# A change to a kernel

A Trainium2 kernel in Tile for eight cores. Each change is traced through the code before it is run; then its result is given, and at the end why.

## The inputs

From the reference program:

~~~python
D_MODEL = 4096
BATCH = 1
SEQ = 256
DEPTH = 1
HEAD_DIM = 128
N_HEADS = D_MODEL // HEAD_DIM
N_HEADS_A = N_HEADS // 2
N_HEADS_B = N_HEADS - N_HEADS_A
D_A = N_HEADS_A * HEAD_DIM
D_B = N_HEADS_B * HEAD_DIM
D_MIX = D_A + D_B
DILATED_PATTERNS = ((128, 1), (512, 4), (2048, 16))
Q_BLOCK = 128
NSA_KV_HEADS = 2
NSA_GROUP = N_HEADS_B // NSA_KV_HEADS
D_KV_B = NSA_KV_HEADS * HEAD_DIM
CMP_BLOCK = 32
CMP_STRIDE = 16
CMP_HIDDEN = 2 * HEAD_DIM
SLC_BLOCK = 64
SLC_TOP = 16
SLC_LOCAL = 2
WIN_B = 512
NORM_EPS = 1e-6
kernel_name = 'hybrid_dilated_nsa_block'
_drawn_inputs = setup_float32
def setup_float32(seed: int = 0) -> dict:
    key = jax.random.key(0)
    ks = jax.random.split(key, 14)
    d_in = sum(_in_widths())
    f = CMP_BLOCK * HEAD_DIM
    nrm = jax.random.normal
    return {
        'x': nrm(ks[0], (BATCH, SEQ, D_MODEL), jnp.float32),
        'norm_g': 1.0 + 0.02 * nrm(ks[1], (DEPTH, D_MODEL), jnp.float32),
        'w_in': nrm(ks[2], (DEPTH, D_MODEL, d_in), jnp.float32) * D_MODEL ** -0.5,
        'cmp_k_pe': 0.1 * nrm(ks[3], (DEPTH, CMP_BLOCK, HEAD_DIM), jnp.float32),
        'cmp_k_w1': nrm(ks[4], (DEPTH, f, CMP_HIDDEN), jnp.float32) * f ** -0.5,
        'cmp_k_w2': nrm(ks[5], (DEPTH, CMP_HIDDEN, HEAD_DIM), jnp.float32) * CMP_HIDDEN ** -0.5,
        'cmp_v_pe': 0.1 * nrm(ks[6], (DEPTH, CMP_BLOCK, HEAD_DIM), jnp.float32),
        'cmp_v_w1': nrm(ks[7], (DEPTH, f, CMP_HIDDEN), jnp.float32) * f ** -0.5,
        'cmp_v_w2': nrm(ks[8], (DEPTH, CMP_HIDDEN, HEAD_DIM), jnp.float32) * CMP_HIDDEN ** -0.5,
        'out_g_a': 1.0 + 0.02 * nrm(ks[9], (DEPTH, D_A), jnp.float32),
        'out_g_b': 1.0 + 0.02 * nrm(ks[10], (DEPTH, D_B), jnp.float32),
        'w_out': nrm(ks[11], (DEPTH, D_MIX, D_MODEL), jnp.float32) * D_MIX ** -0.5,
        'final_g': 1.0 + 0.02 * nrm(ks[12], (D_MODEL,), jnp.float32),
    }
def setup_float32(seed=0):
    import zlib
    import numpy as np
    out = dict(_drawn_inputs(seed))
    spreads = {}
    factors = {'norm_g': 3.205,
     'cmp_k_pe': 8.0,
     'out_g_a': 30.867,
     'out_g_b': 32.096,
     'final_g': 8.297,
     'cmp_v_pe': 5.465}
    for name, (base, spread) in spreads.items():
        noise = np.random.default_rng([zlib.crc32(name.encode()), seed]).standard_normal(out[name].shape)
        drawn = base * np.exp(spread * noise) if base else spread * noise
        out[name] = jnp.asarray(drawn.astype(out[name].dtype))
    for name, factor in factors.items():
        out[name] = (out[name] * factor).astype(out[name].dtype)
    return out
def setup_inputs():
    return {k: jnp.asarray(v).astype(jnp.bfloat16) for k, v in setup_float32(0).items()}
~~~

## The kernel

This version passes the check below.

~~~python
import math
import numpy as np
import concourse.bass as bass
from concourse import mybir
from concourse.libnrt import PhysicalAddress, get_dma_mask_from_physical, logical_to_physical_core_id
F32 = mybir.dt.float32
BF16 = mybir.dt.bfloat16
ALU = mybir.AluOpType
ACT = mybir.ActivationFunctionType
AX = mybir.AxisListType
ET = mybir.EngineType
NEG = -1.0e30
EPS = 1e-6
QA, KA, VA, ZA, QB, KV, ZB, GB = 0, 2048, 4096, 6144, 8192, 10240, 11776, 13824
CORES = ("core_a", "core_b", "hbm")
def input_shard_spec():
    return {
        "x": (None, None, CORES),
        "norm_g": (None, CORES),
        "cmp_k_pe": (None, CORES, None),
        "cmp_k_w1": (None, CORES, None),
        "cmp_v_pe": (None, CORES, None),
        "cmp_v_w1": (None, CORES, None),
        "out_g_a": (None, CORES),
        "out_g_b": (None, CORES),
        "w_out": (None, None, CORES),
        "final_g": (CORES,),
    }
def _slopes():
    sl = (2.0 ** (-8.0 * np.arange(1, 17) / 16)).astype(np.float32).reshape(8, 1, 2)
    return np.ascontiguousarray(np.broadcast_to(sl, (8, 128, 2)))
def kernel(tc, ins, outs):
    nc = tc.nc
    x, w_in, w_out, out = ins["x"], ins["w_in"], ins["w_out"], outs[0]
    sl_np = _slopes()
    sl_d = nc.inline_tensor(sl_np, name="slope_const")
    pe_, dve, act, pool, sp = nc.tensor, nc.vector, nc.scalar, nc.gpsimd, nc.sync
    groups = [list(range(8))]
    with (
        tc.sbuf_pool(name="sb", bufs=1) as sb,
        tc.sbuf_pool(name="wp", bufs=33) as wp,
        tc.sbuf_pool(name="tmp", bufs=3) as tp,
        tc.psum_pool(name="ps", bufs=8) as pp,
        tc.manual_schedule(),
    ):
        def bank(dt=F32):
            t = pp.tile([128, 512 if dt == F32 else 1024], dt, name="bank", tag="bank")
            return t
        xn = sb.tile([128, 2, 512], BF16, name="xn")
        ng = sb.tile([128, 4], BF16, name="ng")
        x_s = [sb.tile([128, 130 if p == 3 else 128], F32, name=f"x_s{p}") for p in range(4)]
        x_all = [sb.tile([128, 8, 130 if p == 3 else 128], F32, name=f"x_all{p}") for p in range(4)]
        idf = sb.tile([128, 128], F32, name="idf")
        idb = sb.tile([128, 128], BF16, name="idb")
        onesb = sb.tile([128, 128], BF16, name="onesb")
        rows = sb.tile([128, 128], BF16, name="rows")
        hg = sb.tile([128, 4, 128], BF16, name="hg")
        pc = sb.tile([128, 4, 128], BF16, name="pc")
        cols = sb.tile([128, 12], F32, name="cols")
        mA = sb.tile([128, 384], F32, name="mA")
        mC = sb.tile([128, 2, 15], F32, name="mC")
        cend = sb.tile([128, 2, 15], F32, name="cend")
        rvis = sb.tile([128, 2], F32, name="rvis")
        slp = sb.tile([128, 2], F32, name="slp")
        jrow = sb.tile([128, 384], F32, name="jrow")
        mB = sb.tile([128, 384], F32, name="mB")
        biasA = sb.tile([128, 2, 384], F32, name="biasA")
        biasB = sb.tile([128, 2, 384], F32, name="biasB")
        biasC = sb.tile([128, 2, 30], F32, name="biasC")
        warm = sb.tile([128, 512], BF16, name="warm")
        rr = sb.tile([128, 2], F32, name="rr")
        mhalf = sb.tile([128, 2], F32, name="mhalf")
        R = sb.tile([128, 256], F32, name="R")
        gates = sb.tile([128, 2, 6], F32, name="gates")
        w1 = sb.tile([128, 2, 4, 256], BF16, name="w1")
        w2 = sb.tile([128, 2, 2, 128], BF16, name="w2")
        gfr = sb.tile([128, 512], BF16, name="gfr")
        gfin = sb.tile([128, 512], BF16, name="gfin")
        gin = sb.tile([128, 4, 48], BF16, name="gin")
        g_s = sb.tile([128, 8, 12], F32, name="g_s")
        g_all = sb.tile([128, 8, 12], F32, name="g_all")
        kv_s = sb.tile([128, 2, 192], BF16, name="kv_s")
        kv_all = sb.tile([128, 2, 1536], BF16, name="kv_all")
        kvg = sb.tile([128, 2, 4, 128], BF16, name="kvg")
        kwT = sb.tile([128, 2, 256], BF16, name="kwT")
        cT = sb.tile([128, 2, 2, 272], BF16, name="cT")
        rl = sb.tile([128, 2, 4, 30], BF16, name="rl")
        h_s = sb.tile([128, 120], F32, name="h_s")
        h_all = sb.tile([128, 8, 120], F32, name="h_all")
        kcmpT = sb.tile([128, 15], BF16, name="kcmpT")
        vcmp = sb.tile([128, 128], BF16, name="vcmp")
        qbT = sb.tile([128, 2, 256], BF16, name="qbT")
        qaT = sb.tile([128, 2, 256], BF16, name="qaT")
        kaT = sb.tile([128, 2, 256], BF16, name="kaT")
        va = sb.tile([128, 2, 256], BF16, name="va")
        I32 = mybir.dt.int32
        cntA, dist, dmod = biasA[:, 1, :], biasA[:, 0, :].bitcast(I32), biasB[:].bitcast(I32)
        oT = sb.tile([128, 2, 256], F32, name="oT")
        hitA = oT[:].rearrange("p a c -> p (a c)")[:, 0:384]
        y_s = [sb.tile([128, 130], F32, name=f"y_s{i}") for i in range(4)]
        y_all = [sb.tile([128, 8, 130], F32, name=f"y_all{i}") for i in range(4)]
        rab = sb.tile([128, 2, 2], F32, name="rab")
        tmpo = sb.tile([128, 2, 512], F32, name="tmpo")
        ss_s = [sb.tile([128, 2 + i], F32, name=f"ss_s{i}") for i in range(2)]
        ss_all = [sb.tile([128, 8, 2 + i], F32, name=f"ss_all{i}") for i in range(2)]
        u_all = [sb.tile([128, 8, 128], F32, name=f"u_all{i}") for i in range(4)]
        shared = [t[:] for t in x_all] + [kv_all[:], h_all[:], g_all[:]] + [t[:] for t in y_all] + [t[:] for t in u_all] + [t[:] for t in ss_all]
        with tc.collective(replica_groups=groups, shared_outs=shared, sems=15) as cc:
            dve.memset(warm[:], 0.0)
            dve.memset(rows[:], 0.0)
            pool.memset(idf[:], 1.0)
            pool.affine_select(out=idf[:], in_=idf[:], pattern=[[-1, 128]], compare_op=ALU.is_equal,
                               fill=0.0, base=0, channel_multiplier=1)
            pool.tensor_copy(idb[:], idf[:])
            def after(inst, first, reason):
                tc.add_manual_dep(
                    inst.ins, first.ins.name,
                    mybir.DependencyInfo(mybir.DependencyClass.Sync, mybir.DependencyReason.DATA),
                    reason=reason)
            last = []
            DEPTH = 4
            def dma(out_ap, in_ap, paced=True):
                d = sp.dma_start(out=out_ap, in_=in_ap)
                if paced:
                    if len(last) >= DEPTH:
                        after(d, last[-DEPTH], "pace")
                    last.append(d)
                return d
            def kslice(t, i):
                return t.rearrange("(r q p) c -> q p r c", q=4, p=128)[i // 2, :, 4 * (i % 2):4 * (i % 2) + 4, :]
            def wtile():
                return wp.tile([128, 4, 262], BF16, name="wc", tag="wc")
            def wload(c0, i):
                t = wtile()
                dma(t[:, :, 0:256], kslice(w_in[0, :, bass.ds(c0, 256)], i))
                return t
            apid = act.partition_id()
            sp.dma_start(out=xn[:, :, 0:128], in_=x[0, :, 0:128].rearrange("(t p) c -> p t c", p=128))
            sp.dma_start(out=ng[:], in_=ins["norm_g"][0, :].rearrange("(k p) -> p k", p=128))
            sp.dma_start(out=xn[:, :, 128:512], in_=x[0, :, 128:512].rearrange("(t p) c -> p t c", p=128))
            pid = sp.partition_id()
            vpid = dve.partition_id()
            first = {ET.SP: sp.snap((8 - pid) >> 3)}
            vhalf = nc.s_assert_within(vpid >> 2, 0, 1, skip_runtime_bounds_check_because="core index is below 8")
            p512 = sp.snap(pid * 512)
            p256 = sp.snap(pid * 256)
            p192 = sp.snap(pid * 192 + (KV - 64))
            wA = [[wtile()], [], [], []]
            last.append(act.dma_start(out=wA[0][0][:, :, 0:256],
                                      in_=kslice(w_in[0, :, bass.ds(act.snap(apid * 256 + VA), 256)], 0)))
            qb0 = wtile()
            act.dma_start(out=qb0[:, 0:2, 0:256],
                          in_=kslice(w_in[0, :, bass.ds(act.snap(apid * 256 + QB), 256)], 0)[:, 0:2, :])
            row_loads = [(rows[0:2, :], ins["out_g_a"][0, :].rearrange("(k p) -> k p", p=128)),
                         (rows[2:4, :], ins["out_g_b"][0, :].rearrange("(k p) -> k p", p=128)),
                         (rows[4:8, :], ins["cmp_k_pe"][0, :, :]), (rows[8:12, :], ins["cmp_v_pe"][0, :, :])]
            wbank = bank()
            def warmup(n):
                for _ in range(n):
                    pe_.matmul(wbank[:], warm[:, 0:128], warm[:], start=True, stop=True)
            warmup(4)
            def xpiece(p):
                if p == 0:
                    txs = [bank(BF16), bank(BF16)]
                    for tt in range(2):
                        pe_.transpose(txs[tt][:, 0:128], xn[:, tt, 0:128], idb[:])
                    for tt in range(2):
                        ev = dve.tensor_tensor(out=x_s[0][:, tt * 64:(tt + 1) * 64].bitcast(BF16), in0=txs[tt][:, 0:128],
                                               in1=ng[:, 0:1].to_broadcast([128, 128]), op=ALU.mult)
                    return ev
                tx = bank(BF16)
                for tt in range(2):
                    pe_.transpose(tx[:, tt * 128:(tt + 1) * 128], xn[:, tt, p * 128:(p + 1) * 128], idb[:])
                return dve.tensor_tensor(out=x_s[p][:, 0:128].bitcast(BF16), in0=tx[:, 0:256],
                                         in1=ng[:, p:p + 1].to_broadcast([128, 256]), op=ALU.mult)
            ev0 = xpiece(0)
            warmup(1)
            for p in range(1, 4):
                xpiece(p)
            warmup(3)
            for tt in range(2):
                junk = tp.tile([128, 512], BF16, name="junk", tag="junk")
                act.activation(out=junk[:], in_=xn[:, tt, :], func=ACT.Square,
                               accum_out=x_s[3][:, 128 + tt:129 + tt])
            due = {}
            def bcast(i, dst, src, pat, dep=None, more=False, kind="repeat"):
                inc = cc.remote_dma_broadcast_einops(dst, src, remote_sem=cc.sems[i], **{kind: pat})
                if dep is not None:
                    after(cc.last_trigger, dep, "order on the DMA engines")
                due.setdefault(i, []).append((inc, dst))
                if not more:
                    cc.wait_inc(cc.sems[i], sum(n for n, _ in due[i]), acquire=[d for _, d in due[i]])
            for i in range(8):
                for a, c0 in enumerate((p256 + VA, p256 + QB, p256 + KA, p256 + QA)):
                    if i or a > 0:
                        if i == 0 and a == 1:
                            dma(qb0[:, 2:4, 0:256], kslice(w_in[0, :, bass.ds(c0, 256)], 0)[:, 2:4, :])
                            after(last[-1], ev0, "after the first piece")
                            wA[a].append(qb0)
                        elif i == 0:
                            t = wtile()
                            src = kslice(w_in[0, :, bass.ds(c0, 256)], 0)
                            dma(t[:, 0:2, 0:256], src[:, 0:2, :], False)
                            dma(t[:, 2:4, 0:256], src[:, 2:4, :])
                            wA[a].append(t)
                        else:
                            wA[a].append(wload(c0, i))
                        if i == 4 and a == 1:
                            dma(slp[:], sl_d[bass.ds(pid, 1), :, :].rearrange("o p c -> p (o c)"), False)
                        if i in (2, 3, 4, 5) and a == 3:
                            dma(*row_loads[i - 2], False)
                        if i == 3 and a == 2:
                            dma(gin[:], w_in[0, bass.ds(p512, 512), GB:GB + 48].rearrange("(q p) c -> p q c", p=128), False)
            def consts_0():
                pool.memset(onesb[:], 1.0)
                pool.memset(mhalf[:], -0.5)
                pool.memset(hg[:], 0.0)
                pool.memset(gfr[:], 0.0)
                pool.memset(pc[:], 0.0)
                pool.iota(jrow[:, 0:128], pattern=[[1, 128]], base=0, channel_multiplier=0,
                          allow_small_or_imprecise_dtypes=True)
                pool.iota(jrow[:, 128:384], pattern=[[1, 256]], base=0, channel_multiplier=0,
                          allow_small_or_imprecise_dtypes=True)
                pool.memset(mB[:], 0.0)
                pool.affine_select(out=mB[:, 0:128], in_=mB[:, 0:128], pattern=[[-1, 128]],
                                   compare_op=ALU.is_ge, fill=NEG, base=0, channel_multiplier=1)
                pool.affine_select(out=mB[:, 128:384], in_=mB[:, 128:384], pattern=[[-1, 256]],
                                   compare_op=ALU.is_ge, fill=NEG, base=128, channel_multiplier=1)
                pool.iota(dist[:, 0:128], pattern=[[-1, 128]], base=1024, channel_multiplier=1)
                pool.iota(dist[:, 128:384], pattern=[[-1, 256]], base=1024 + 128, channel_multiplier=1)
                pool.iota(cend[:], pattern=[[0, 2], [16, 15]], base=31, channel_multiplier=0,
                          allow_small_or_imprecise_dtypes=True)
                pool.memset(mC[:], 0.0)
                pool.affine_select(out=mC[:], in_=mC[:], pattern=[[128, 2], [-16, 15]], compare_op=ALU.is_ge, fill=NEG,
                                   base=-31, channel_multiplier=1)
                pool.memset(rvis[:], 1.0)
                pool.affine_select(out=rvis[:], in_=rvis[:], pattern=[[128, 2]], compare_op=ALU.is_ge, fill=0.0,
                                   base=-31, channel_multiplier=1)
            def xcast(p):
                bcast(p, x_all[p][:], x_s[p][:], "R p c -> S p R c", last_x[(0, 5, 12, 19)[p]] if p else None, more=(p == 3))
            last_x = list(last)
            xcast(0)
            consts_0()
            seqs = {"kv": [], "zb": [], "za": []}
            for i in range(8):
                seqs["kv"].append(wload(p192, i))
            dma(w2[:, 0], ins["cmp_k_w2"][0].rearrange("(p i) c -> p i c", i=2), False)
            dma(w1[:, 0], ins["cmp_k_w1"][0].rearrange("(i p) c -> p i c", p=128))
            dma(w1[:, 1], ins["cmp_v_w1"][0].rearrange("(i p) c -> p i c", p=128))
            for nm, off in (("za", ZA), ("zb", ZB)):
                for i in range(8):
                    seqs[nm].append(wload(p256 + off, i))
                    if nm == "za" and i == 3:
                        dma(w2[:, 1], ins["cmp_v_w2"][0].rearrange("(p i) c -> p i c", i=2), False)
            wo = []
            korder = [(br, h, r) for br in range(2) for h in range(2) for r in range(8)]
            for n in range(16):
                br, h, r = korder[2 * n]
                t = wtile()
                src = w_out[0, br * 2048:(br + 1) * 2048, :].rearrange("(r h p) c -> h p r c", h=2, p=128)
                dma(t[:].rearrange("p a b -> p (a b)")[:, 0:1024].rearrange("p (a b) -> p a b", a=2),
                    src[h, :, r:r + 2, :])
                wo.append(t)
                if n == 3:
                    dma(gfr[0:128:32, :], ins["final_g"][:].partition_broadcast(4), False)
            def xk(kt, lo=0, n=256):
                return x_all[kt // 8][:, kt % 8, lo // 2:(lo + n) // 2].bitcast(BF16)
            vap, qbp, kap, qap = ([bank(), bank()] for _ in range(4))
            def rms_scale(dst, src, n):
                dve.tensor_scalar(out=dst, in0=src, scalar1=1.0 / n, scalar2=EPS, op0=ALU.mult, op1=ALU.add)
                pool.tensor_tensor(out=dst, in0=dst, in1=mhalf[:, 0:dst.shape[1]], op=ALU.pow)
            diag = sb.tile([128, 2, 2, 128], BF16, name="diag")
            rhl = sb.tile([128, 2, 2], F32, name="rhl")
            rhb = sb.tile([128, 2], BF16, name="rhb")
            SC = 128.0 ** -0.5
            for i in range(8):
                for j in range(4):
                    for tt in range(2):
                        pe_.matmul(vap[tt][:, 0:256], xk(4 * i + j, tt * 128, 128), wA[0][i][:, j, 0:256],
                                   start=(4 * i + j == 0), stop=(4 * i + j == 31))
                if i == 1:
                    dve.tensor_scalar(out=cntA, in0=dist, scalar1=1024.0 + 128.0, scalar2=None, op0=ALU.is_le)
                    for n, m in enumerate((3, 15)):
                        dve.tensor_scalar(out=dmod[:, n, :], in0=dist, scalar1=m, scalar2=None, op0=ALU.bitwise_and)
                        dve.tensor_scalar(out=hitA, in0=dmod[:, n, :], scalar1=0.0, scalar2=None, op0=ALU.is_equal)
                        dve.tensor_tensor(out=cntA, in0=cntA, in1=hitA, op=ALU.add)
                    dve.tensor_scalar(out=mA[:], in0=cntA, scalar1=0.5, scalar2=NEG, op0=ALU.is_lt, op1=ALU.mult)
                    dve.tensor_tensor(out=mA[:], in0=mA[:], in1=mB[:], op=ALU.add)
                    for edge, step in ((1.5, math.log(2.0)), (2.5, math.log(1.5))):
                        dve.tensor_scalar(out=hitA, in0=cntA, scalar1=edge, scalar2=step, op0=ALU.is_gt, op1=ALU.mult)
                        dve.tensor_tensor(out=mA[:], in0=mA[:], in1=hitA, op=ALU.add)
                for a, dst in ((1, qbp), (2, kap), (3, qap)):
                    if i == 7 and a == 3:
                        cb = bank()
                        pe_.matmul(cb[:, 0:12], rows[:], idb[:, 0:12], start=True, stop=True)
                        act.activation(out=cols[:, 0:4], in_=cb[:, 0:4], func=ACT.Copy, scale=0.5)
                        act.activation(out=cols[:, 4:12], in_=cb[:, 4:12], func=ACT.Copy)
                        rp = bank()
                        for tt in range(2):
                            for p in range(2):
                                pe_.matmul(rp[:, tt * 128:(tt + 1) * 128], onesb[:], diag[:, p, tt, :],
                                           start=(p == 0), stop=(p == 1))
                    for j in range(4):
                        for h in range(2):
                            pe_.matmul(dst[h][:, 0:256], wA[a][i][:, j, h * 128:(h + 1) * 128], xk(4 * i + j),
                                       start=(4 * i + j == 0), stop=(4 * i + j == 31))
                    if i == 0 and a == 2:
                        for p in range(1, 4):
                            xcast(p)
                            if p == 1:
                                for t in u_all:
                                    pool.memset(t[:], 0.0)
                        act.activation(out=g_s[:].bitcast(BF16).rearrange("p s (q c) -> p s q c", q=4),
                                       in_=gin[:].rearrange("p q (s c) -> p s q c", s=8), func=ACT.Copy)
                        bcast(3, g_all[:], g_s[:], "R p S f -> S p R f", kind="rearrange")
                        for n in range(8):
                            pool.tensor_copy(seqs["kv"][n][:, :, 256:262],
                                             g_all[:, 4 * (n % 2):4 * (n % 2) + 4, 3 * (n // 2):3 * (n // 2) + 3].bitcast(BF16))
                    if i == 6 and a == 1:
                        dve.tensor_reduce(out=rr[:], in_=x_all[3][:, :, 128:130].rearrange("p r t -> p t r"),
                                          axis=AX.X, op=ALU.add)
                        rms_scale(rr[:], rr[:], 4096.0)
                        dve.tensor_copy(rhb[:], rr[:])
                        dve.tensor_copy(rhl[:, 0, :], rhb[:])
                        dve.tensor_tensor(out=rhl[:, 1, :], in0=rr[:], in1=rhl[:, 0, :], op=ALU.subtract)
                        for p in range(2):
                            for tt in range(2):
                                dve.tensor_scalar(out=diag[:, p, tt, :], in0=idb[:], scalar1=rhl[:, p, tt:tt + 1],
                                                  scalar2=None, op0=ALU.mult)
                        for h in range(2):
                            dve.scalar_tensor_tensor(out=biasB[:, h, :], in0=jrow[:], scalar=slp[:, h:h + 1], in1=mB[:],
                                                     op0=ALU.mult, op1=ALU.add)
                            dve.scalar_tensor_tensor(out=biasA[:, h, :], in0=jrow[:], scalar=slp[:, h:h + 1], in1=mA[:],
                                                     op0=ALU.mult, op1=ALU.add)
                            dve.scalar_tensor_tensor(out=biasC[:, h, :], in0=cend[:].rearrange("p t c -> p (t c)"), scalar=slp[:, h:h + 1],
                                                 in1=mC[:].rearrange("p t c -> p (t c)"), op0=ALU.mult, op1=ALU.add)
                    if i == 7 and a == 1:
                        for tt in range(2):
                            act.activation(out=va[:, tt, :], in_=vap[tt][:, 0:256], func=ACT.Copy, scale=rr[:, tt:tt + 1])
            dve.tensor_copy(R[:], rp[:, 0:256])
            for h in range(2):
                for dst, src, sc in ((qaT, qap, SC), (kaT, kap, 1.0)):
                    dve.scalar_tensor_tensor(out=dst[:, h, :], in0=src[h][:, 0:256], scalar=sc, in1=R[:],
                                             op0=ALU.mult, op1=ALU.mult)
            for h in range(2):
                dve.scalar_tensor_tensor(out=qbT[:, h, :], in0=qbp[h][:, 0:256], scalar=SC, in1=R[:],
                                         op0=ALU.mult, op1=ALU.mult)
            kvp = []
            def kv_k(i):
                for tt in range(2) if i == 0 else ():
                    kvp.append(bank())
                for kt in range(4 * i, 4 * i + 4):
                    for tt in range(2):
                        pe_.matmul(kvp[tt][:, 0:198], xk(kt, tt * 128, 128), seqs["kv"][i][:, kt % 4, 64:262],
                                   start=(kt == 0), stop=(kt == 31))
            def z_k(nm, box, *chunks):
                for i in chunks:
                    for h in range(2) if i == 0 else ():
                        box[h] = bank()
                    for kt in range(4 * i, 4 * i + 4):
                        for h in range(2):
                            pe_.matmul(box[h][:, 0:256], seqs[nm][i][:, kt % 4, h * 128:(h + 1) * 128],
                                       xk(kt), start=(kt == 0), stop=(kt == 31))
            def s_stage(qT, kT):
                ps = bank()
                pe_.matmul(ps[:, 0:128], qT[:, 0:128], kT[:, 0:128], start=True, stop=True)
                pe_.matmul(ps[:, 128:384], qT[:, 128:256], kT, start=True, stop=True)
                return ps
            def m_stage(ps, bias):
                m = tp.tile([128, 8], F32, name="mm", tag="mm", bufs=7)
                e = tp.tile([128, 384], BF16, name="ee", tag="ee", bufs=6)
                for i, (lo, hi) in enumerate(((0, 128), (128, 384))):
                    t = tp.tile([128, 256], F32, name="sc", tag="sc", bufs=4)
                    dve.tensor_tensor_reduce(out=t[:, 0:hi - lo], in0=ps[:, lo:hi], in1=bias[:, lo:hi], scale=-1.0,
                                             scalar=3.0e38, op0=ALU.add, op1=ALU.min, accum_out=m[:, i:i + 1])
                    act.activation(out=e[:, lo:hi], in_=t[:, 0:hi - lo], func=ACT.Exp, bias=m[:, i:i + 1], scale=-1.0,
                                   accum_out=m[:, 2 + i:3 + i])
                return e, m
            def g_stage(em, gate):
                e, m = em
                p = tp.tile([128, 384], BF16, name="pt", tag="pt", bufs=6)
                dve.reciprocal(out=m[:, 4:6], in_=m[:, 2:4])
                for i, (lo, hi) in enumerate(((0, 128), (128, 384))):
                    if gate is None:
                        dve.tensor_scalar(out=p[:, lo:hi], in0=e[:, lo:hi], scalar1=m[:, 4 + i:5 + i], scalar2=None,
                                          op0=ALU.mult)
                    else:
                        dve.tensor_scalar(out=p[:, lo:hi], in0=e[:, lo:hi], scalar1=m[:, 4 + i:5 + i], scalar2=gate(i),
                                          op0=ALU.mult, op1=ALU.mult)
                return p
            def t_stage(p):
                t = bank(BF16)
                for i in range(3):
                    dst = (0, 1, 2)[i]
                    pe_.transpose(t[:, dst * 128:(dst + 1) * 128], p[:, i * 128:(i + 1) * 128], idb[:])
                pT = tp.tile([128, 384], BF16, name="pT", tag="pT", bufs=6)
                act.activation(out=pT[:], in_=t[:, 0:384], func=ACT.Copy)
                return pT
            def pv_stage(po, pT, v0, v1, first, lastp):
                pe_.matmul(po[:, 0:256], v0, pT[:, 0:256], start=first, stop=False, skip_group_check=True)
                pe_.matmul(po[:, 128:256], v1, pT[:, 256:384], start=False, stop=lastp, skip_group_check=True)
            zab, zbb = {}, {}
            gr = sb.tile([128, 2, 6], F32, name="gr")
            def finish_o(idx, po):
                if idx < 2:
                    dve.tensor_copy(oT[:, idx, :], po[:, 0:256])
                sq = tp.tile([128, 256], BF16, name="sq", tag="sq", bufs=2)
                act.activation(out=sq[:], in_=po[:, 0:256], func=ACT.Square)
                return sq
            def ss_stage(idx, sq):
                s = bank()
                for tt in range(2):
                    pe_.matmul(s[:, tt:tt + 1], sq[:, tt * 128:(tt + 1) * 128], onesb[:, 0:1], start=True, stop=True)
                dve.tensor_copy(y_s[idx][:, 128:130], s[:, 0:2])
            def z_act(box, h):
                zs = tp.tile([128, 256], F32, name="zs", tag="zs", bufs=2)
                dve.tensor_tensor(out=zs[:], in0=box[h][:, 0:256], in1=R[:], op=ALU.mult)
                th = tp.tile([128, 256], F32, name="th", tag="th", bufs=2)
                act.activation(out=th[:], in_=zs[:], func=ACT.Tanh, scale=0.5)
                return zs, th
            def z_out(idx, zt, o, eng):
                zs, th = zt
                y, gcol = y_s[idx][:, 0:128].bitcast(BF16), cols[:, idx:idx + 1]
                if eng is dve:
                    dve.scalar_tensor_tensor(out=th[:], in0=th[:], scalar=1.0, in1=zs[:], op0=ALU.add, op1=ALU.mult)
                    dve.scalar_tensor_tensor(out=y, in0=o, scalar=gcol, in1=th[:], op0=ALU.mult, op1=ALU.mult)
                else:
                    eng.tensor_scalar(out=th[:], in0=th[:], scalar1=1.0, scalar2=gcol, op0=ALU.add, op1=ALU.mult)
                    eng.tensor_tensor(out=th[:], in0=th[:], in1=zs[:], op=ALU.mult)
                    eng.tensor_tensor(out=y, in0=th[:], in1=o, op=ALU.mult)
                bcast((6, 13, 7, 8)[idx], y_all[idx][:], y_s[idx][:], "R p c -> S p R c")
            def pv_b(psT, pwT, pcT):
                po = bank()
                pv_stage(po, psT, kvg[:, 0, 1, :], kvg[:, 1, 1, :], True, False)
                pv_stage(po, pwT, kvg[:, 0, 3, :], kvg[:, 1, 3, :], False, False)
                pe_.matmul(po[:, 0:256], vcmp[:], pcT, start=False, stop=True, skip_group_check=True)
                return po
            def c_stage():
                ps = bank()
                for h in range(2):
                    for tt in range(2):
                        pe_.matmul(ps[:, (2 * h + tt) * 15:(2 * h + tt) * 15 + 15], qbT[:, h, tt * 128:(tt + 1) * 128],
                                   kcmpT[:], start=True, stop=True)
                t = sb.tile([128, 4, 15], F32, name="tc")
                mc = sb.tile([128, 3, 4], F32, name="mc")
                ec = sb.tile([128, 4, 15], F32, name="ec")
                dve.tensor_tensor(out=t[:].rearrange("p a c -> p (a c)"), in0=ps[:, 0:60],
                                  in1=biasC[:].rearrange("p h c -> p (h c)"), op=ALU.add)
                dve.tensor_reduce(out=mc[:, 0, :], in_=t[:], axis=AX.X, op=ALU.max)
                dve.tensor_tensor(out=t[:], in0=t[:], in1=mc[:, 0, :].unsqueeze(2).to_broadcast([128, 4, 15]),
                                  op=ALU.subtract)
                act.activation(out=ec[:], in_=t[:], func=ACT.Exp)
                dve.tensor_reduce(out=mc[:, 1, :], in_=ec[:], axis=AX.X, op=ALU.add)
                dve.reciprocal(out=mc[:, 2, :], in_=mc[:, 1, :])
                dve.tensor_tensor(out=mc[:, 2, :].rearrange("p (h t) -> p h t", h=2),
                                  in0=mc[:, 2, :].rearrange("p (h t) -> p h t", h=2),
                                  in1=gates[:].rearrange("p t (h b) -> p h t b", h=2)[:, :, :, 0], op=ALU.mult)
                dve.tensor_tensor(out=pc[:, :, 0:15], in0=ec[:], in1=mc[:, 2, :].unsqueeze(2).to_broadcast([128, 4, 15]),
                                  op=ALU.mult)
                return pc
            def ct_stage(pc):
                t = bank(BF16)
                for i in range(4):
                    pe_.transpose(t[:, i * 128:(i + 1) * 128], pc[:, i, :], idb[:])
                pcT = sb.tile([128, 512], BF16, name="pcT")
                act.activation(out=pcT[:], in_=t[:, 0:512], func=ACT.Copy)
                return pcT
            gate = lambda h, b: (lambda tt: gates[:, tt, h * 3 + b:h * 3 + b + 1])
            kv_k(0)
            kv_k(1)
            sa0 = s_stage(qaT[:, 0, :], kaT[:, 0, :])
            ea0 = m_stage(sa0, biasA[:, 0])
            kv_k(2)
            kv_k(3)
            sa1 = s_stage(qaT[:, 1, :], kaT[:, 1, :])
            ea1 = m_stage(sa1, biasA[:, 1])
            pa0 = g_stage(ea0, None)
            for i in range(4, 8):
                kv_k(i)
            pa1 = g_stage(ea1, None)
            for tt in range(2):
                kvcopy = act.activation(out=kv_s[:, tt, :], in_=kvp[tt][:, 0:192], func=ACT.Copy, scale=rr[:, tt:tt + 1])
                dve.tensor_scalar(out=gr[:, tt, :], in0=kvp[tt][:, 192:198], scalar1=rr[:, tt:tt + 1],
                                  scalar2=None, op0=ALU.mult)
            after(last[48], kvcopy, "after the keys and values")
            bcast(4, kv_all[:].rearrange("p a (r c) -> p a r c", r=8), kv_s[:], "R p a c -> S p a R c")
            act.activation(out=gates[:], in_=gr[:], func=ACT.Tanh, scale=0.5)
            dve.tensor_scalar(out=gates[:], in0=gates[:], scalar1=0.5, scalar2=0.5, op0=ALU.mult, op1=ALU.add)
            g0v = gates[:].rearrange("p t (h b) -> p t h b", h=2)[:, :, :, 0]
            dve.tensor_tensor(out=g0v, in0=g0v, in1=rvis[:].unsqueeze(2).to_broadcast([128, 2, 2]), op=ALU.mult)
            z_k("za", zab, 0)
            pa0T = t_stage(pa0)
            pa1T = t_stage(pa1)
            z_k("za", zab, 1)
            po = bank()
            pv_stage(po, pa0T, va[:, 0, 0:128], va[:, 1, 0:128], True, True)
            sqa0 = finish_o(0, po)
            z_k("za", zab, 2)
            po = bank()
            pv_stage(po, pa1T, va[:, 0, 128:256], va[:, 1, 128:256], True, True)
            sqa1 = finish_o(1, po)
            z_k("za", zab, 3)
            vgrp = dve.snap(vhalf * 128)
            kvv = kv_all[:].rearrange("p t (i c) -> p t i c", c=256)
            for tt in range(2):
                dve.tensor_copy(kvg[:, tt], kvv[:, tt, 2:6, bass.ds(vgrp, 128)])
            tk2 = bank(BF16)
            for a, c in ((0, 0), (1, 2)):
                for tt in range(2):
                    pe_.transpose(tk2[:, a * 256 + tt * 128:a * 256 + (tt + 1) * 128], kvg[:, tt, c, :], idb[:])
            act.activation(out=kwT[:].rearrange("p a t -> p (a t)"), in_=tk2[:, 0:512], func=ACT.Copy)
            tkv = [bank(BF16), bank(BF16)]
            for kvi in range(2):
                for g in range(2):
                    for tt in range(2):
                        c0 = kvi * 256 + g * 128
                        pe_.transpose(tkv[kvi][:, g * 256 + tt * 128:g * 256 + (tt + 1) * 128],
                                      kv_all[:, tt, c0:c0 + 128], idb[:])
            dve.tensor_copy(cT[:, 0, :, 0:256], tkv[0][:, 0:512].rearrange("p (g t) -> p g t", g=2))
            act.activation(out=cT[:, 1, :, 0:256], in_=tkv[1][:, 0:512].rearrange("p (g t) -> p g t", g=2), func=ACT.Copy)
            vl = dve.snap(vpid * 4)
            for kvi in range(2):
                dve.tensor_tensor(out=rl[:, kvi].rearrange("p i (g c) -> p g i c", g=2),
                                  in0=cT[:, kvi, :, bass.ds(vl, 240)].rearrange("p g (c s) -> p g s c", s=16)[:, :, 0:4, :],
                                  in1=cols[:, 4 + kvi * 4:8 + kvi * 4].unsqueeze(1).unsqueeze(3).to_broadcast([128, 2, 4, 15]),
                                  op=ALU.add)
            z_k("za", zab, 4)
            ss0 = s_stage(qbT[:, 0, :], kwT[:, 0, :])
            es0 = m_stage(ss0, biasB[:, 0])
            hp = bank()
            for kvi in range(2):
                for half in range(2):
                    o0 = (kvi * 2 + half) * 30
                    for i in range(4):
                        pe_.matmul(hp[:, o0:o0 + 30], w1[:, kvi, i, half::2], rl[:, kvi, i, :],
                                   start=(i == 0), stop=(i == 3))
            hcopy = dve.tensor_copy(h_s[:], hp[:, 0:120])
            after(last[54], hcopy, "after the hidden layer")
            bcast(5, h_all[:], h_s[:], "R p c -> S p R c")
            ss_stage(0, sqa0)
            ss_stage(1, sqa1)
            sw0 = s_stage(qbT[:, 0, :], kwT[:, 1, :])
            ew0 = m_stage(sw0, biasB[:, 0])
            z_k("za", zab, 5)
            ss1 = s_stage(qbT[:, 1, :], kwT[:, 0, :])
            es1 = m_stage(ss1, biasB[:, 1])
            sw1 = s_stage(qbT[:, 1, :], kwT[:, 1, :])
            ew1 = m_stage(sw1, biasB[:, 1])
            z_k("za", zab, 6, 7)
            hh = sb.tile([128, 4, 15], F32, name="hh")
            vg15 = dve.snap(vhalf * 15)
            dve.tensor_reduce(out=hh[:], in_=h_all[:].rearrange("p r (a c) -> p a c r", a=4)[:, :, bass.ds(vg15, 15), :],
                              axis=AX.X, op=ALU.add)
            h2 = sb.tile([128, 4, 15], F32, name="h2")
            dve.tensor_tensor(out=h2[:], in0=hh[:], in1=hh[:], op=ALU.mult)
            dve.tensor_scalar(out=h2[:], in0=h2[:], scalar1=0.044715, scalar2=1.0, op0=ALU.mult, op1=ALU.add)
            dve.tensor_tensor(out=h2[:], in0=h2[:], in1=hh[:], op=ALU.mult)
            act.activation(out=h2[:], in_=h2[:], func=ACT.Tanh, scale=0.7978845608028654)
            ps0 = g_stage(es0, gate(0, 1))
            dve.scalar_tensor_tensor(out=hg[:, :, 0:15], in0=h2[:], scalar=1.0, in1=hh[:], op0=ALU.add, op1=ALU.mult)
            pw0 = g_stage(ew0, gate(0, 2))
            zt0 = z_act(zab, 0)
            zt1 = z_act(zab, 1)
            z_out(0, zt0, oT[:, 0, :], pool)
            z_out(1, zt1, oT[:, 1, :], pool)
            z_k("zb", zbb, 0)
            z_k("zb", zbb, 1)
            cp = bank()
            for half in range(2):
                pe_.matmul(cp[:, 0:15], w2[:, 0, half, :], hg[:, half, 0:15], start=(half == 0), stop=(half == 1))
            for half in range(2):
                pe_.matmul(cp[:, 128:256], hg[:, 2 + half, :], w2[:, 1, half, :], start=(half == 0), stop=(half == 1))
            dve.tensor_scalar(out=kcmpT[:], in0=cp[:, 0:15], scalar1=0.5, scalar2=None, op0=ALU.mult)
            dve.tensor_scalar(out=vcmp[:], in0=cp[:, 128:256], scalar1=0.5, scalar2=None, op0=ALU.mult)
            ps1 = g_stage(es1, gate(1, 1))
            pw1 = g_stage(ew1, gate(1, 2))
            ps0T = t_stage(ps0)
            pw0T = t_stage(pw0)
            z_k("zb", zbb, 2)
            pc = c_stage()
            z_k("zb", zbb, 3)
            ps1T = t_stage(ps1)
            pw1T = t_stage(pw1)
            z_k("zb", zbb, 4)
            z_k("zb", zbb, 5)
            pcT = ct_stage(pc)
            z_k("zb", zbb, 6)
            pb0 = pv_b(ps0T, pw0T, pcT[:, 0:256])
            sqb0 = finish_o(2, pb0)
            pb1 = pv_b(ps1T, pw1T, pcT[:, 256:512])
            sqb1 = finish_o(3, pb1)
            z_k("zb", zbb, 7)
            ss_stage(2, sqb0)
            ss_stage(3, sqb1)
            zt2 = z_act(zbb, 0)
            zt3 = z_act(zbb, 1)
            z_out(2, zt2, pb0[:, 0:256], dve)
            z_out(3, zt3, pb1[:, 0:256], dve)
            def branch_scale(br):
                s4 = tp.tile([128, 2, 2], F32, name="s4", tag="s4", bufs=2)
                for h in range(2):
                    v = y_all[br * 2 + h][:, :, 128:130]
                    dve.tensor_reduce(out=s4[:, h, :], in_=v.rearrange("p r t -> p t r"), axis=AX.X, op=ALU.add)
                dve.tensor_tensor(out=rab[:, br, :], in0=s4[:, 0, :], in1=s4[:, 1, :], op=ALU.add)
                rms_scale(rab[:, br, :], rab[:, br, :], 2048.0)
            def oproj(br, outs_, hs=(0, 1), rs=range(8), first=True):
                for h in hs:
                    for r in rs:
                        n = (br * 2 + h) * 8 + r
                        wt = wo[n // 2][:].rearrange("p a b -> p (a b)")[:, (n % 2) * 512:(n % 2) * 512 + 512]
                        for tt, dst, lo, hi in outs_:
                            pe_.matmul(dst[:, 0:hi - lo], y_all[br * 2 + h][:, r, tt * 64:(tt + 1) * 64].bitcast(BF16),
                                       wt[:, lo:hi], start=(first and h == 0 and r == 0), stop=(h == 1 and r == 7))
            cuts = ((0, 0, 256), (0, 256, 512), (1, 0, 256), (1, 256, 448), (1, 448, 512))
            ssc = (0, 1, 0, 1, 2)
            moved = ((0, 0, 256), (0, 256, 512), (1, 0, 256), (1, 256, 512))
            psem = (10, 11, 12, 14)
            def cut_of(i, r):
                return u_all[i][:, r, :]
            def to_rank0(tt, before, later):
                ss_inc = None
                for arm in tc.SwitchCoreId([ET.Pool]):
                    rank = arm.logical % 8
                    root = PhysicalAddress.from_phys(
                        logical_to_physical_core_id(arm.logical - rank, arm.node_id_4), node_id=arm.node_id_4)
                    def piece(i):
                        cc.remote_dma(cut_of(i, rank), cut_of(i, 0), remote_sem=cc.sems[psem[i]], pid=root.pnc,
                                      routing_id=root.rid,
                                      dma_engine_mask=get_dma_mask_from_physical(arm.pa.phys, root.phys))
                    if rank:
                        piece(before)
                    ss_inc = cc.remote_dma_broadcast_einops(ss_all[tt][:], ss_s[tt][:], remote_sem=cc.sems[9 + 3 * tt],
                                                            repeat="R p c -> S p R c")
                    if rank:
                        piece(later)
                        if tt:
                            cc.wait_inc(cc.sems[12], ss_inc, acquire=[ss_all[1][:]])
                    else:
                        inc = 0
                        for k in range(1, 8):
                            peer = logical_to_physical_core_id(arm.logical + k, arm.node_id_4)
                            inc += bin(get_dma_mask_from_physical(peer, root.phys)).count("1")
                        cc.wait_inc(cc.sems[psem[before]], inc + tt * ss_inc,
                                    acquire=[cut_of(before, slice(1, 8))] + [ss_all[1][:]] * tt)
                        cc.wait_inc(cc.sems[psem[later]], inc, acquire=[cut_of(later, slice(1, 8))])
                if not tt:
                    cc.wait_inc(cc.sems[9], ss_inc, acquire=[ss_all[0][:]])
            us = {}
            hl = mB[:, 0:64].bitcast(BF16).rearrange("p (a c) -> p a c", a=2)
            rinv = mB[:, 64:65]
            def split_last():
                tt, lo, hi = cuts[4]
                dve.tensor_scalar(out=hl[:, 0, :], in0=tmpo[:, tt, lo:hi], scalar1=rinv, scalar2=None, op0=ALU.mult)
                dve.scalar_tensor_tensor(out=hl[:, 1, :], in0=tmpo[:, tt, lo:hi], scalar=rinv, in1=hl[:, 0, :],
                                         op0=ALU.mult, op1=ALU.subtract)
            def square_last():
                tt, lo, hi = cuts[4]
                junk = tp.tile([128, 512], BF16, name="junk", tag="junk")
                act.activation(out=junk[:, 0:hi - lo], in_=accb[4][:, 0:hi - lo], func=ACT.Square,
                               scale=rab[:, 1, tt:tt + 1], accum_out=ss_s[tt][:, 2:3])
            def gain_last():
                tt, lo, hi = cuts[4]
                v = cut_of(3, 0).bitcast(BF16)
                dve.tensor_tensor(out=v[:, 0:lo - 256], in0=us[tt][:, 256:lo], in1=gfin[:, 256:lo], op=ALU.mult)
                dve.scalar_tensor_tensor(out=v[:, lo - 256:256], in0=accb[4][:, 0:hi - lo], scalar=rab[:, 1, tt:tt + 1],
                                         in1=gfin[:, lo:hi], op0=ALU.mult, op1=ALU.mult)
            def mix(i):
                tt, lo, hi = cuts[i]
                n = hi - lo
                if tt not in us:
                    us[tt] = tp.tile([128, 512], F32, name="u", tag="u", bufs=2)
                dve.scalar_tensor_tensor(out=us[tt][:, lo:hi], in0=accb[i][:, 0:n], scalar=rab[:, 1, tt:tt + 1],
                                         in1=tmpo[:, tt, lo:hi], op0=ALU.mult, op1=ALU.add)
            def square(i):
                tt, lo, hi = cuts[i]
                n = hi - lo
                junk = tp.tile([128, 512], BF16, name="junk", tag="junk")
                act.activation(out=junk[:, 0:n], in_=us[tt][:, lo:hi], func=ACT.Square, accum_out=ss_s[tt][:, ssc[i]:ssc[i] + 1])
            def square_dve(i):
                tt, lo, hi = cuts[i]
                n = hi - lo
                junk = tp.tile([128, 512], BF16, name="junk", tag="junk")
                dve.tensor_tensor_reduce(out=junk[:, 0:n], in0=us[tt][:, lo:hi], in1=us[tt][:, lo:hi], scale=1.0, scalar=0.0,
                                         op0=ALU.mult, op1=ALU.add, accum_out=ss_s[tt][:, ssc[i]:ssc[i] + 1])
            def gain(i, eng=dve):
                tt, lo, hi = moved[i]
                eng.tensor_tensor(out=cut_of(i, 0).bitcast(BF16), in0=us[tt][:, lo:hi],
                                  in1=gfin[:, lo:hi], op=ALU.mult)
            def tail1(i):
                mix(i)
                square(i)
                gain(i)
            epst = sb.tile([128, 1], F32, name="epst")
            seen = sb.tile([128, 8], F32, name="seen")
            rt = sb.tile([128, 2, 4], F32, name="rt")
            def root(tt):
                dve.tensor_reduce(out=rt[:, tt, 1:2], in_=ss_all[tt][:], axis=AX.XY, op=ALU.add)
                act.activation(out=rt[:, tt, 2:3], in_=rt[:, tt, 1:2], func=ACT.Sqrt, scale=1.0 / 4096.0, bias=epst[:])
            def recip(tt):
                dve.reciprocal(out=rt[:, tt, 3:4], in_=rt[:, tt, 2:3])
            def put(tt, half, r0, n, on_act=False):
                v = u_all[2 * tt + half][:, r0:r0 + n, :].bitcast(BF16)
                if on_act:
                    act.activation(out=v, in_=v, func=ACT.Copy, scale=rt[:, tt, 3:4])
                else:
                    dve.tensor_scalar(out=v, in0=v, scalar1=rt[:, tt, 3:4], scalar2=None, op0=ALU.mult)
            def store(tt, half, r0, n):
                v = u_all[2 * tt + half][:, r0:r0 + n, :].bitcast(BF16)
                stores.append((out[0, tt * 128:(tt + 1) * 128, :].rearrange("p (r c) -> p r c", r=8)
                               [:, r0:r0 + n, half * 256:half * 256 + 256], v))
            stores = []
            acca = [bank(), bank()]
            accb = [bank() for _ in range(5)]
            def part(i, hs=(0, 1)):
                tt, lo, hi = cuts[i]
                if i == 4:
                    for p in range(2):
                        pe_.matmul(accb[4][:, 0:hi - lo], idb[:], hl[:, p, :], start=(p == 0), stop=False)
                oproj(1, ((tt, accb[i], lo, hi),), hs, first=(i < 4))
            def plus_x(tt):
                dve.scalar_tensor_tensor(out=tmpo[:, tt, :], in0=acca[tt][:], scalar=rab[:, 0, tt:tt + 1],
                                         in1=xn[:, tt, :], op0=ALU.mult, op1=ALU.add)
            a_both = ((0, acca[0], 0, 512), (1, acca[1], 0, 512))
            oproj(0, a_both, (0,))
            oproj(0, a_both, (1,), range(6))
            oproj(0, a_both[:1], (1,), range(6, 8))
            dve.stream_shuffle(gfin[:], gfr[:], [0] * 32)
            branch_scale(0)
            dve.memset(epst[:], EPS)
            act.activation(out=rt[:, 0, 0:1], in_=epst[:], func=ACT.Sqrt)
            branch_scale(1)
            dve.reciprocal(out=rinv, in_=rab[:, 1, 1:2])
            plus_x(0)
            part(0, (0,))
            part(1, (0,))
            part(0, (1,))
            tail1(0)
            part(1, (1,))
            tail1(1)
            to_rank0(0, 0, 1)
            oproj(0, a_both[1:], (1,), range(6, 8))
            plus_x(1)
            root(0)
            split_last()
            part(2)
            recip(0)
            put(0, 0, 4, 4)
            put(0, 0, 0, 4, on_act=True)
            mix(2)
            square(2)
            put(0, 1, 0, 2, on_act=True)
            gain(2)
            part(3)
            mix(3)
            square_dve(3)
            part(4)
            square_last()
            gain_last()
            to_rank0(1, 2, 3)
            put(0, 1, 2, 2, on_act=True)
            put(0, 1, 4, 4)
            root(1)
            act.copy(seen[:, 7:8], u_all[2][:, 1:2, 0])
            recip(1)
            put(1, 0, 6, 2)
            put(1, 0, 2, 4)
            put(1, 0, 0, 2, on_act=True)
            put(1, 1, 4, 4)
            put(1, 1, 0, 4)
            for piece in ((0, 0, 4, 4), (0, 0, 0, 4), (0, 1, 0, 4), (0, 1, 4, 4),
                          (1, 0, 6, 2), (1, 0, 0, 6), (1, 1, 0, 8)):
                store(*piece)
            for arm in tc.Switch(first, 2):
                if arm == 1:
                    for dst, src in stores:
                        sp.dma_start(out=dst, in_=src)
~~~

## The check

Each version is built for the chip and then run in the instruction-level simulator with its race detector on. The run must end, and the outputs must be finite and agree with the reference within bounds. A version can fail by a data race, a semaphore race, a deadlock, NaN or inf, wrong values, a read of memory that it has not written, or a refusal by the build. The simulator fills memory that was never written with NaN and refuses most reads of bytes that still belong to an earlier tile. Tile gives a tile its slot at its first write; tiles of one tag take their slots in the order in which the code first writes them, while other ready work may be reordered; a deadlock over slots is found when the kernel is built. The race detector takes semaphore waits and drains, with what follows from them, as order. Queue order serves between TensorE's matmuls and transposes, except in the row-tile case below; on another engine it does not order a compute instruction's write after an earlier compute instruction's read, whatever the distance. It also counts as data races, when nothing orders them, two engines on one PSUM bank and 32-partition quadrant, reads included; two matmuls from different row tiles of one tiling mode into one bank and quadrant; and two Pool instructions in which different Q7 cores both read or both write the same 16 partitions, the cores being counted from each operand's start partition. A wait on an engine's compute instruction covers its earlier compute instructions. Most reads of SBUF or PSUM bytes last written under another tensor's name are refused, padding included.

## Change 1, to the kernel above

~~~diff
--- before.py
+++ after.py
@@ -141,6 +141,7 @@
             pid = sp.partition_id()
             vpid = dve.partition_id()
             first = {ET.SP: sp.snap((8 - pid) >> 3)}
+            vfirst, afirst = dve.snap((8 - vpid) >> 3), act.snap((8 - apid) >> 3)
             vhalf = nc.s_assert_within(vpid >> 2, 0, 1, skip_runtime_bounds_check_because="core index is below 8")
             p512 = sp.snap(pid * 512)
             p256 = sp.snap(pid * 256)
@@ -727,6 +728,7 @@
             dve.stream_shuffle(gfin[:], gfr[:], [0] * 32)
             branch_scale(0)
             dve.memset(epst[:], EPS)
+            dve.memset(rt[:], 1.0)
             act.activation(out=rt[:, 0, 0:1], in_=epst[:], func=ACT.Sqrt)
             branch_scale(1)
             dve.reciprocal(out=rinv, in_=rab[:, 1, 1:2])
@@ -740,15 +742,19 @@
             to_rank0(0, 0, 1)
             oproj(0, a_both[1:], (1,), range(6, 8))
             plus_x(1)
-            root(0)
             split_last()
+            for arm in tc.Switch({ET.DVE: vfirst, ET.Activation: afirst}, 2):
+                if arm == 1:
+                    root(0)
+                    recip(0)
+                    put(0, 0, 4, 4)
+                    put(0, 0, 0, 4, on_act=True)
             part(2)
-            recip(0)
-            put(0, 0, 4, 4)
-            put(0, 0, 0, 4, on_act=True)
             mix(2)
             square(2)
-            put(0, 1, 0, 2, on_act=True)
+            for arm in tc.Switch({ET.Activation: afirst}, 2):
+                if arm == 1:
+                    put(0, 1, 0, 2, on_act=True)
             gain(2)
             part(3)
             mix(3)
~~~

### Trace

1. Hunks in order.
 (a) Adds `vfirst` and `afirst`, one snapped register value each on DVE and ACT, from `vpid` and `apid`.
 (b) Adds `dve.memset(rt[:], 1.0)` before the first ACT write to `rt`; `rt` is [128,2,4] F32.
 (c) Moves `root(0)`, `recip(0)`, `put(0, 0, 4, 4)` and `put(0, 0, 0, 4, on_act=True)` into a DVE+ACT Switch after `split_last()` and before `part(2)`. It touches `rt[:,0,1:4]`, `ss_all[0]` and `u_all[0]`, and reads `epst`.
 (d) Puts `put(0, 1, 0, 2, on_act=True)` in an ACT-only Switch after `square(2)`. It touches `u_all[1][:,0:2]` and reads `rt[:,0,3:4]`.
 No PSUM bank, pool tag or collective semaphore is added.

2. Are the registers right? For core 0, (8-0)>>3 = 1; core 1 gives 7>>3 = 0; core 4 gives 4>>3 = 0; core 7 gives 1>>3 = 0. So arm 1 is rank 0 alone. `apid = act.partition_id()` comes well above, and `vpid` is set on the line before `first`. The expression has the form of `sp.snap((8 - pid) >> 3)`, and each value is made on the engine that branches on it. ACT and DVE therefore take the same arm on one core, so no engine waits inside an arm for a partner that went the other way. The dict form matches `first = {ET.SP: ...}`.

3. Who needs the skipped results on ranks 1 to 7? The DRAM stores sit under `tc.Switch(first, 2)` with `if arm == 1`, so only rank 0 writes `out`. `u_all[0]` is read after this point only by those stores. The skipped scaling there reaches no output. On rank 0 the same instructions run with the same operands, so its values are unchanged.

4. What still reads `rt[:,0,3:4]` on ranks 1 to 7? `put(0, 1, 2, 2, on_act=True)` and `put(0, 1, 4, 4)` stay unconditional. `recip(0)`, the usual writer, is skipped. Would that be NaN from unwritten bytes? The memset writes all eight columns of `rt` under that name on every rank, so the scale is 1.0 there. Their tensor operand is `u_all[1][:,2:8]`, which `pool.memset(t[:], 0.0)` over `u_all` filled. The product is 0 × 1.0, finite. `root(1)` writes `rt[:,1,1:2]` and then reads it. Columns never rewritten hold 1.0.

5. Is the memset ordered with ACT's early write? `act.activation(out=rt[:, 0, 0:1], ...)` overlaps the whole-tile memset, a cross-engine write after write that Tile tracks and joins with a semaphore. It also already waits for the DVE memset of `epst`, which is just ahead of the `rt` memset, so the new dependency only moves the wait one instruction on. DVE against DVE: `root(0)` overwrites columns 1 and 3 much later, and `split_last()` in between has its second instruction read `hl[:, 0, :]` from its first, which needs a wait on DVE's own progress. By the stated check, that wait covers the earlier memset. The Trainium skill's VectorE page warns that the DRAIN does not make a same-engine read-after-write safe. Here the late DVE read of `rt[:,0,3:4]` on arm 0 has that intervening wait, so it does not rest on the DRAIN.

6. Ordering inside arm 1 on rank 0. DVE reduces `ss_all[0]` into column 1; ACT Sqrt reads column 1 and writes column 2; DVE reciprocal writes column 3; DVE scales `u_all[0][:,4:8]`; ACT scales `u_all[0][:,0:4]`. It is a chain without a cycle. `ss_all[0]` is acquired by `cc.wait_inc(cc.sems[9], ss_inc, acquire=[ss_all[0][:]])` outside the rank switch; `u_all[0][:,1:8]` by the wait on `psem[0]` = sem 10. Both were issued in `to_rank0(0, 0, 1)` before the Switch. Cut 0 was written by `gain(0)` on DVE earlier. No pool tile is allocated in an arm.

7. The second Switch. ACT reads column 3, written in the first Switch by DVE, and `u_all[1][:,0:2]`, with cut 0 from `gain(1)` and cut 1 from the remote write acquired on sem 11. All producers come earlier in the written order. On rank 0 the later ACT `put(0, 1, 2, 2)` touches 2:4, covered by the same sem 11 acquire.

8. Does skipping these instructions drop an order that ranks 1 to 7 relied on? ACT's `put(0, 1, 2, 2)` writes `u_all[1][:,2:4]`, last written by the Pool memset. ACT's `square_last()` reads `rab[:,1]`, which Pool's `pow` produced after the memset, so a wait on Pool exists outside any arm. DVE reads `rab` too in `plus_x` and `mix`. The remote send of `cut_of(1, 0)` reads cut 0 only; puts at 2:4 and 4:8 do not overlap it, and nobody now rewrites cut 0 of `u_all[0]` or `u_all[1]` on those ranks. That removes accesses and creates no conflict.

9. Can a faster rank overrun a receiver? `ss_all[0]` and `ss_all[1]` are separate tiles, each broadcast into once. Pieces 2 and 3 land in `u_all[2]` and `u_all[3]`, which rank 0 zeroed before Pool's `pow` on `rr`; its broadcast of `kv_s`, data that each sender needed, waits for `kvcopy`, which reads `rr`. The waits on sems 9 and 12 stay outside the new Switches, so increment counts match their waits as before. No semaphore wait was removed.

10. Does the move stall another engine into a cycle? `part(2)` and `part(3)` on PE use `y_all`, `wo`, `accb`; `part(4)` needs `hl` from `split_last()`, which now precedes the Switch. Rank 0's DVE waits in the arm for pieces 0 and 1, whose senders issued them in their own `to_rank0(0, ...)`, which needs nothing from rank 0's arm. Pool on rank 0 reaches `to_rank0(1, 2, 3)` later. No cycle.

11. How Tile evens out its own semaphores when a two-engine arm is empty is not on the printed lines. The printed code already has Switches with uneven arms on Pool and SP, though each with one engine; a two-engine one is the unseen part. ACT's Sqrt inside an arm needs its table; the Trainium skill's ScalarE page says a compiler pass puts a load before every activation needing one.

12. Weighing. Riskiest new access: ranks 1 to 7 reading `rt[:,0,3:4]` in the unconditional `put(0, 1, ...)` calls, closed by `dve.memset(rt[:], 1.0)`. Remaining doubt is semaphore handling around the two-engine Switch, a possible race or build fault with no line showing it. The forecast is a pass.

Verdict before the run: it passes the check (chance of passing: 80 in 100).

### Result

The version passed the check.

## Why change 1 passed

A near version read memory that it had not written, or went out of bounds:

~~~text
concourse.bass_interp.WorkerFailure: Worker process crashed during simulation: 3 (exit code 1), 4 (exit code 1), 5 (exit code 1), 6 (exit code 1), 7 (exit code 1), 8 (exit code 1)
Worker 3 raised RuntimeError: Attempt to read data for sbuf tensor rt_1239 (id: 212) accessed memory that's uninitialized
(The other workers' errors are in this exception's `raised`, and on stderr.)
~~~

From that version to this one:

~~~diff
--- before.py
+++ after.py
@@ -729,4 +729,5 @@
             branch_scale(0)
             dve.memset(epst[:], EPS)
+            dve.memset(rt[:], 1.0)
             act.activation(out=rt[:, 0, 0:1], in_=epst[:], func=ACT.Sqrt)
             branch_scale(1)
~~~

The easiest place to break is the scale `rt[:, 0, 3:4]` on cores whose `vfirst` and `afirst` are 0. There the moved `recip(0)`, the column's only other writer, does not run. Two readers stay outside any arm: `put(0, 1, 2, 2, on_act=True)` on ACT and `put(0, 1, 4, 4)` on DVE.

`dve.memset(rt[:], 1.0)` keeps this right: it writes the whole tile on every core before both. The tensor operand there, `u_all[1][:, 2:8]`, was zeroed by `pool.memset(t[:], 0.0)`, so the product is finite, and the stores under `if arm == 1` on `first` use none of it. On core 0 the arms run the same arithmetic, and `recip(0)` overwrites the 1.0 before any scaling.

The near version differs only by lacking that memset. Six workers crashed, and the printed error, from worker 3, is a read of uninitialized data in `rt_1239`. The message names no instruction; likely the reader is one of those two puts. The rule, that memory never written may as a rule not be read, comes from the stated check and the message. The skipped writes to `u_all[0]` and `u_all[1][:, 0:2]` feed only core 0's stores, so skipping them elsewhere loses nothing.

The trace in hindsight. The forecast was right. Step 4 decided it: it named both unconditional puts, the skipped `recip(0)` and the memset that covers them; the near version's message fits it.

Step 5 is false in "`root(0)` overwrites columns 1 and 3": `root(0)` writes column 1 on DVE and column 2 on ACT, and `recip(0)` writes column 3. Its ordering argument survives, since `recip(0)` also follows `split_last()`.

Step 9 is too strong in "No semaphore wait was removed". The `cc.wait_inc` calls all stay, but the one for sem 9 only declares a count; before the end of the kernel its wait falls on a later read of the acquired buffer. The only read of `ss_all[0]` is in `root(0)`, so cores 1 to 7 no longer wait there for sem 9. The count is still waited for at the end of the kernel, so the conclusion stands.

Step 10 is false in "Rank 0's DVE waits in the arm for pieces 0 and 1". DVE reads `ss_all[0]` and `u_all[0]` there, so of the two pieces it needs only piece 0. Piece 1 lands in `u_all[1]`, which ACT reads first, in the second Switch. The absence of a cycle survives, since the senders issue both pieces in `to_rank0(0, 0, 1)`.

Step 11 rested on unseen builder handling of a two-engine Switch with an empty arm; the run settles that for this build and simulator, not for the chip.

To carry over. When a change moves a computation into an arm that only one core takes, list every reader of its results left outside the arm and check that each reads bytes written on the other cores, as `dve.memset(rt[:], 1.0)` ensures here.
